# A change to a kernel

A Trainium2 kernel in Tile for eight cores. Each change is traced through the code before it is run; then its result is given, and at the end why.

## The inputs

From the reference program:

~~~python
D_MODEL = 1024
BATCH = 1
SEQ = 2048
DEPTH = 1
D_MIX = D_MODEL
MLSTM_HEADS = 4
MLSTM_DH = (D_MIX // 2) // MLSTM_HEADS
MLSTM_W = MLSTM_HEADS * MLSTM_DH
GLA_HEADS = 4
GLA_DV = (D_MIX // 2) // GLA_HEADS
GLA_DK = GLA_DV // 2
GLA_WV = GLA_HEADS * GLA_DV
GLA_WK = GLA_HEADS * GLA_DK
GLA_GATE_RANK = 16
GLA_GATE_NORM = 16.0
CONV_WIDTH = 4
MLSTM_CHUNK = 128
GLA_CHUNK = 64
D_PROJ = 4 * MLSTM_W + 2 * MLSTM_HEADS + 2 * GLA_WK + 2 * GLA_WV + GLA_GATE_RANK
N_GROUPS = 4
EXPERTS_PER_GROUP = 8
N_EXPERTS = N_GROUPS * EXPERTS_PER_GROUP
TOP_K = 2
D_EXPERT = D_MODEL // 2
MOE_BLOCK = 256
EPS = 1e-6
kernel_name = 'hymba_mlstm_gla_hmoe'
_drawn_inputs = setup_float32
def setup_float32(seed: int = 0) -> dict:
    key = jax.random.key(0)
    ks = jax.random.split(key, 20)
    f32 = jnp.float32
    nrm = lambda k, shape, scale: jax.random.normal(k, shape, f32) * scale
    x = jax.random.normal(ks[0], (BATCH, SEQ, D_MODEL), f32)
    norm_mix = 1.0 + nrm(ks[1], (DEPTH, D_MODEL), 0.02)
    w_in = nrm(ks[2], (DEPTH, D_MODEL, D_PROJ), D_MODEL ** -0.5)
    conv_w = nrm(ks[3], (DEPTH, CONV_WIDTH, 2 * MLSTM_W), CONV_WIDTH ** -0.5)
    conv_b = nrm(ks[4], (DEPTH, 2 * MLSTM_W), 0.02)
    i_bias = nrm(ks[5], (DEPTH, MLSTM_HEADS), 0.1)
    f_bias = jnp.linspace(3.0, 6.0, MLSTM_HEADS, dtype=f32)[None, :] + nrm(ks[6], (DEPTH, MLSTM_HEADS), 0.1)
    b_mlstm_gate = jnp.concatenate([i_bias, f_bias], axis=-1)
    w_gla_gate = nrm(ks[7], (DEPTH, GLA_GATE_RANK, GLA_WK), GLA_GATE_RANK ** -0.5)
    b_gla_gate = nrm(ks[8], (DEPTH, GLA_WK), 0.1)
    head_norm = 1.0 + nrm(ks[9], (DEPTH, D_MIX), 0.02)
    w_out = nrm(ks[10], (DEPTH, D_MIX, D_MODEL), D_MIX ** -0.5)
    norm_ffn = 1.0 + nrm(ks[11], (DEPTH, D_MODEL), 0.02)
    w_group = nrm(ks[12], (DEPTH, D_MODEL, N_GROUPS), D_MODEL ** -0.5)
    b_group = nrm(ks[13], (DEPTH, N_GROUPS), 0.01)
    w_expert = nrm(ks[14], (DEPTH, D_MODEL, N_EXPERTS), D_MODEL ** -0.5)
    b_expert = nrm(ks[15], (DEPTH, N_EXPERTS), 0.01)
    w_gu = nrm(ks[16], (DEPTH, N_EXPERTS, D_MODEL, 2 * D_EXPERT), D_MODEL ** -0.5)
    w_down = nrm(ks[17], (DEPTH, N_EXPERTS, D_EXPERT, D_MODEL), D_EXPERT ** -0.5)
    norm_final = 1.0 + nrm(ks[18], (D_MODEL,), 0.02)
    return {'x': x, 'norm_mix': norm_mix, 'w_in': w_in, 'conv_w': conv_w, 'conv_b': conv_b,
            'b_mlstm_gate': b_mlstm_gate, 'w_gla_gate': w_gla_gate, 'b_gla_gate': b_gla_gate,
            'head_norm': head_norm, 'w_out': w_out, 'norm_ffn': norm_ffn, 'w_group': w_group,
            'b_group': b_group, 'w_expert': w_expert, 'b_expert': b_expert, 'w_gu': w_gu,
            'w_down': w_down, 'norm_final': norm_final}
def setup_float32(seed=0):
    import zlib
    import numpy as np
    out = dict(_drawn_inputs(seed))
    spreads = {}
    factors = {'conv_b': 3.605,
     'head_norm': 2.688,
     'b_group': 22.474,
     'b_expert': 15.99,
     'norm_final': 8.417,
     'norm_ffn': 3.207}
    for name, (base, spread) in spreads.items():
        noise = np.random.default_rng([zlib.crc32(name.encode()), seed]).standard_normal(out[name].shape)
        drawn = base * np.exp(spread * noise) if base else spread * noise
        out[name] = jnp.asarray(drawn.astype(out[name].dtype))
    for name, factor in factors.items():
        out[name] = (out[name] * factor).astype(out[name].dtype)
    return out
def setup_inputs():
    return {k: jnp.asarray(v).astype(jnp.bfloat16) for k, v in setup_float32(0).items()}
~~~

## The kernel

This version passes the check below. Parts that the changes do not touch are left out, as marked.

~~~python
from contextlib import ExitStack
import ml_dtypes
import numpy as np
import concourse.bass as bass
import concourse.tile as tile
from concourse import mybir
BF = mybir.dt.bfloat16
F32 = mybir.dt.float32
I32 = mybir.dt.int32
ACT = mybir.ActivationFunctionType
OP = mybir.AluOpType
AX = mybir.AxisListType
GROUPS = [list(range(8))]
EPS = 1e-6
KS = 128 ** -0.5
SEG = [(h * 129, 129) for h in range(4)] + [(516, 128), (644, 128)]
STW = 772
def input_shard_spec():
    return {}
def _const(nc, name, arr):
    return nc.inline_tensor(np.ascontiguousarray(arr), name=name)
def kernel(tc, ins, outs, dbg=None):
    nc = tc.nc
    sync, act, vec, pool, pe = nc.sync, nc.scalar, nc.vector, nc.gpsimd, nc.tensor
# ... lines 25 to 27 left out
    cp = es.enter_context(tc.sbuf_pool(name="const", bufs=1))
    pp = es.enter_context(tc.psum_pool(name="ps", bufs=1))
    def ps_mm(shape, name, dtype=F32):
        return pp.tile(shape, dtype, tag="mm", bufs=4, name=name)
    def ps_tp(shape, name, dtype=BF):
        return pp.tile(shape, dtype, tag="tp", bufs=2, name=name)
    def ps_sm(shape, name, dtype=F32):
        return pp.tile(shape, dtype, tag="sm", bufs=2, name=name)
# ... lines 36 to 42 left out
    cb[:, 384:512] = 1.0
    cb[:, 512:640] = np.arange(128)[None, :]
    cb[:, 640:768] = (ii <= jj)
    cbd = _const(nc, "cbd", cb.astype(b16))
    ch = np.zeros((4, 1024), np.float32)
    for h in range(4):
        ch[h, h * 128:(h + 1) * 128] = -1.0
        ch[h, 512 + h * 128:512 + (h + 1) * 128] = 1.0
    chd = _const(nc, "chd", ch)
    pt = np.zeros((8, 128, 128), np.float32)
    for c in range(8):
        pt[c, :, 0:8] = np.arange(8) < c
        pt[c, :, 8:16] = np.arange(8) == c - 1
        pt[c, :, 16] = c > 0
        pt[c, :, 17] = np.arange(128)
        pt[c, :, 18] = 2048 + np.arange(128)
        pt[c, :, 20:28] = [0, 1, 16, 17, 32, 33, 48, 49]
        pt[c, :, 28:44] = [(k % 2) * 8 + k // 2 for k in range(16)]
        pt[c, :, 44:108] = np.tile(2048.0 * np.arange(4) - 8192.0, 16)
    ptd = _const(nc, "ptd", pt)
    cbt = cp.tile([128, 768], BF, name="cbt")
    cht = cp.tile([4, 1024], F32, name="cht")
    ptt = cp.tile([128, 128], F32, name="ptt")
    identf = cp.tile([128, 128], F32, name="identf")
    ident, negm, ustrict, ones_b, iota_b, causal = (cbt[:, i * 128:(i + 1) * 128] for i in range(6))
    mask_lt, onehot, pidpos = ptt[:, 0:8], ptt[:, 8:16], ptt[:, 16:17]
    p_col, dum_col, hitab, rowblk, ecode = ptt[:, 17:18], ptt[:, 18:19], ptt[:, 20:28], ptt[:, 28:44], ptt[:, 44:108]
    def selneg(h):
        return cht[:, h * 128:(h + 1) * 128]
    def selpos(h):
        return cht[:, 512 + h * 128:512 + (h + 1) * 128]
    def rsqrt(pool_, x, n, name):
        P = x.shape[0]
        y = pool_.tile([P, n], F32, name=name + "_y")
        t = pool_.tile([P, n], F32, name=name + "_t")
        vec.tensor_scalar(t[:].bitcast(I32), x.bitcast(I32), 1, None, OP.logical_shift_right)
        vec.tensor_scalar(y[:].bitcast(I32), t[:].bitcast(I32), -1.0, 1597463007.0, OP.mult, OP.add)
        for _ in range(3):
            vec.tensor_tensor(t[:], y[:], y[:], OP.mult)
            vec.scalar_tensor_tensor(t[:], t[:], -0.5, x, OP.mult, OP.mult)
            vec.scalar_tensor_tensor(y[:], t[:], 1.5, y[:], OP.add, OP.mult)
        return y
    x = ins["x"]
    xt = cp.tile([128, 2, 1024], BF, name="xt")
    ap_ = ExitStack()
    pw = ap_.enter_context(tc.sbuf_pool(name="phW", bufs=1, side="right"))
    ap2 = ExitStack()
    pa = ap2.enter_context(tc.sbuf_pool(name="phA", bufs=1, side="right"))
    w_in = ins["w_in"]
    gmix = pa.tile([128, 1024], BF, tag="gb", name="gmix")
    act.dma_start(gmix[:], ins["norm_mix"][0:1, :].to_broadcast([128, 1024]))
    act.dma_start(cbt[:], cbd[:, :])
    wg = pa.tile([128, 8, 96], BF, name="wg")
# ... lines 96 to 98 left out
    xh = pa.tile([3, 1024], BF, name="xh")
    sync.dma_start(xh[:], x[0, bass.ds((pid * 256 + 2045) % 2048, 3), :])
    sync.dma_start(ptt[:], ptd[bass.ds(pid, 1), :, :].rearrange("o p c -> (o p) c"))
    for (c0, n, o) in ((2048, 4, 0), (2052, 4, 32), (3592, 16, 64)):
        act.dma_start(wg[:, :, o:o + n], w_in[0, :, c0:c0 + n].rearrange("(k p) c -> p k c", p=128))
    prm = pa.tile([50, 128], BF, name="prm")
    act.dma_start(prm[0:32, :], ins["conv_w"][0].rearrange("i (b p) -> (i b) p", p=128))
    act.dma_start(prm[32:40, :], ins["conv_b"][0].rearrange("(b p) -> b p", p=128))
    act.dma_start(prm[40:42, :], ins["b_gla_gate"][0].rearrange("(b p) -> b p", p=128))
    act.dma_start(prm[42:50, :], ins["norm_ffn"][0].rearrange("(b p) -> b p", p=128))
    bg = pa.tile([36, 1], BF, name="bg")
    sync.dma_start(bg[0:4, :], ins["b_mlstm_gate"][0, 0:4].unsqueeze(1))
    sync.dma_start(bg[32:36, :], ins["b_mlstm_gate"][0, 4:8].unsqueeze(1))
    wgate_b = pa.tile([16, 256], BF, name="wgate_b")
    sync.dma_start(wgate_b[:], ins["w_gla_gate"][0])
    sync.dma_start(cht[:], chd[:, :])
    woff = dict(wqkg=0, wkm=8192, wqm=16384, wvm=24704, wvg=32896, wom=41088, wzg=49280)
    def load_w(name, c0, n):
        t = pw.tile([128, 8, n], BF, name=name, offset=woff[name])
        sync.dma_start(t[:], w_in[0, :, c0:c0 + n].rearrange("(k p) c -> p k c", p=128))
        return t
    wkm = load_w("wkm", 512, 512)
    wqm = load_w("wqm", 0, 512)
    wqkg = load_w("wqkg", 2056, 512)
    wvm = load_w("wvm", 1024, 512)
    wvg = load_w("wvg", 2568, 512)
    wom = load_w("wom", 1536, 512)
    wzg = load_w("wzg", 3080, 512)
    hn = pa.tile([128, 1024], BF, tag="gb", name="hn")
    sync.dma_start(hn[:], ins["head_norm"][0:1, :].to_broadcast([128, 1024]))
    wr_b = cp.tile([128, 8, 36], BF, name="wr_b")
    pool.dma_start(wr_b[:, :, 0:4], ins["w_group"][0].rearrange("(k p) c -> p k c", p=128))
    pool.dma_start(wr_b[:, :, 4:36], ins["w_expert"][0].rearrange("(k p) c -> p k c", p=128))
    rb = cp.tile([128, 36], BF, name="rb")
    pool.dma_start(rb[:, 0:4], ins["b_group"][0:1, :].to_broadcast([128, 4]))
    pool.dma_start(rb[:, 4:36], ins["b_expert"][0:1, :].to_broadcast([128, 32]))
    Xd = nc.dram_tensor("Xd", [2048, 1024], BF)
    Yd = nc.dram_tensor("Yd", [2176, 1024], BF)
    Od = nc.dram_tensor("Od", [2048, 1024], BF)
    zt = cp.tile([128, 256], BF, name="zt")
    pool.memset(zt[:], 0.0)
    wgu, wdn = [None] * 4, [None] * 4
    def load_gu(e, p_, gate=None, **kw):
        wgu[e] = p_.tile([128, 8, 1024], BF, name=f"wgu{e}", **kw)
        if gate is not None:
            vec.tensor_copy(wgu[e][0:1, 0, 0:1], gate)
        sync.dma_start(wgu[e][:], ins["w_gu"][0, bass.ds(pid + 8 * e, 1)].rearrange("o (k p) c -> p (o k) c", p=128))
    def load_dn(e, p_, gate=None, **kw):
        wdn[e] = p_.tile([128, 4, 1024], BF, name=f"wdn{e}", **kw)
        if gate is not None:
            vec.tensor_copy(wdn[e][0:1, 0, 0:1], gate)
        sync.dma_start(wdn[e][:], ins["w_down"][0, bass.ds(pid + 8 * e, 1)].rearrange("o (k p) c -> p (o k) c", p=128))
    load_gu(0, cp)
    w_out = pw.tile([128, 8, 1024], BF, name="w_out", offset=24704)
    sync.dma_start(w_out[:], ins["w_out"][0].rearrange("(k p) c -> p k c", p=128))
    for i in range(4):
        sync.dma_start(Yd[:, i * 256:(i + 1) * 256].rearrange("(b p) f -> p b f", p=128),
                       zt[:].unsqueeze(1).to_broadcast([128, 17, 256]))
    vec.tensor_copy(identf[:], ident)
    pr_ps = ps_tp([128, 50], "pr_ps")
    pe.transpose(pr_ps[:], prm[:], ident[0:50, 0:50])
    prc = cp.tile([128, 50], F32, name="prc")
    vec.tensor_copy(prc[:], pr_ps[:])
    bgf = pa.tile([36, 1], F32, name="bgf")
    vec.tensor_copy(bgf[0:4, :], bg[0:4, :])
    vec.tensor_scalar(bgf[32:36, :], bg[32:36, :], -1.0, None, OP.mult)
    nbgla = pa.tile([128, 2], F32, name="nbgla")
    vec.tensor_scalar(nbgla[:], prc[:, 40:42], -1.0, None, OP.mult)
    wgate = pa.tile([16, 256], F32, name="wgate")
    vec.tensor_copy(wgate[:], wgate_b[:])
    wr = cp.tile([128, 8, 36], F32, name="wr")
    vec.tensor_tensor(wr[:], wr_b[:], prc[:, 42:50].unsqueeze(2).to_broadcast([128, 8, 36]), OP.mult)
    xT = [pa.tile([128, 8, 260], BF, tag=f"xT{i}", name=f"xT{i}") for i in range(2)]
    ssx = pa.tile([128, 3], F32, name="ssx")
    vec.memset(ssx[:], 1.0)
    scr = pa.tile([128, 1024], BF, tag="jk", name="scr")
    act.activation(scr[:], xt[:, 0, :], ACT.Square, accum_out=ssx[:, 0:1])
    scv = pa.tile([128, 1024], F32, tag="f1k", bufs=2, name="scv")
# ... lines 177 to 181 left out
    for b in range(3):
        P = 128 if b < 2 else 3
        src = xt[:, b, :] if b < 2 else xh[:]
        xn = pa.tile([128, 1024], F32, tag="f1k", bufs=2, name="xn")
        xs = [pa.tile([128, 1024], BF, tag=f"xs{i}", bufs=1, name=f"xs{i}") for i in range(2)]
# ... lines 187 to 189 left out
        for i in range(2):
            W = 128 if b < 2 else 4
# ... lines 192 to 197 left out
            else:
                vec.tensor_copy(xT[i][:, :, o0:o0 + P], tp[:, :, 0:P])
    def proj_T(ps, w, c0, M, n0, n1):
        for i in range(2):
            for k in range(8):
                pe.matmul(ps, lhsT=w[:, k, c0:c0 + M], rhs=xT[i][:, k, n0:n1],
                          start=(i == 0 and k == 0), stop=(i == 1 and k == 7))
    def proj_tok(ps, w, b):
        for i in range(2):
            for k in range(8):
                pe.matmul(ps, lhsT=xT[i][:, k, 3 + 128 * b:131 + 128 * b], rhs=w[:, k, :],
                          start=(i == 0 and k == 0), stop=(i == 1 and k == 7))
    psg = ps_mm([96, 256], "psg")
    proj_T(psg[:], wg, 0, 96, 3, 259)
    rgT = pa.tile([16, 256], F32, name="rgT")
    act.copy(rgT[:], psg[64:80, :])
    cs = pa.tile([4, 256], F32, name="cs")
    spf = pa.tile([128, 256], F32, tag="t256", bufs=2, name="spf")[0:4, :]
    act.activation(spf, psg[32:36, :], ACT.Softplus, bias=bgf[32:36, :], scale=-1.0)
    vec.tensor_tensor_scan(cs[:], spf, spf, 0.0, OP.add, OP.bypass)
    gt = pa.tile([128, 256], F32, name="gt")
# ... lines 219 to 221 left out
    p1 = pa.tile([128, 4], F32, name="p1")
# ... lines 223 to 225 left out
    Pc = pa.tile([128, 2, 256], F32, name="Pc")
    for pr in range(2):
        psl = ps_mm([128, 256], "psl")
        pe.matmul(psl[:], lhsT=wgate[:, pr * 128:(pr + 1) * 128], rhs=rgT[:], start=True, stop=True)
        sp = pa.tile([128, 256], F32, tag="t256", bufs=2, name="sp")
        act.activation(sp[:], psl[:], ACT.Softplus, bias=nbgla[:, pr:pr + 1], scale=-1.0)
        vec.tensor_tensor_scan(Pc[:, pr, :], sp[:], sp[:], 0.0, OP.add, OP.bypass)
        vec.tensor_copy(p1[:, pr:pr + 1], Pc[:, pr, 255:256])
    r1 = pa.tile([128, 8, 4], F32, name="r1")
    with tc.collective(replica_groups=GROUPS, shared_outs=[r1[:]], sems=1) as cc:
        (rv,) = cc.sems
        n = cc.remote_dma_broadcast_einops(r1[:], p1[:], remote_sem=rv, repeat="R p f -> S p R f")
        cc.wait_inc(rv, n, acquire=[r1[:]])
    mmv = pa.tile([4, 8], F32, name="mmv")
    Gc = pa.tile([4, 8], F32, name="Gc")
    zz = pa.tile([4, 8], F32, name="zz")
    j8 = pa.tile([128, 8], F32, name="j8")
    m_in = pa.tile([4, 1], F32, name="m_in")
    zc = pa.tile([4, 1], F32, name="zc")
    vec.tensor_tensor_scan(mmv[:], r1[0:4, :, 3], r1[0:4, :, 2], 0.0, OP.max, OP.add)
    vec.tensor_tensor_scan(Gc[:], r1[0:4, :, 2], r1[0:4, :, 2], 0.0, OP.add, OP.bypass)
    vec.tensor_tensor(zz[:], mmv[:], Gc[:], OP.subtract)
    vec.scalar_tensor_tensor(j8[0:4, :], mmv[:], 1.0, onehot[0:4, :], OP.mult, OP.mult, accum_out=m_in[:])
    vec.scalar_tensor_tensor(j8[0:4, :], zz[:], 1.0, onehot[0:4, :], OP.mult, OP.mult, accum_out=zc[:])
    vec.tensor_scalar(zz[:], zz[:], zc[:], 0.0, OP.subtract, OP.min)
    act.activation(zz[:], zz[:], ACT.Exp)
    vec.tensor_tensor(zz[:], zz[:], mask_lt[0:4, :], OP.mult)
# ... lines 253 to 255 left out
    wB = pa.tile([128, 6, 8], F32, name="wB")
    vec.tensor_copy(wB[:, 0:4, :], wBp[:])
    PG = pa.tile([128, 2, 8], F32, name="PG")
    PGc = pa.tile([128, 2], F32, name="PGc")
# ... lines 260 to 265 left out
    Mr = pa.tile([4, 256], F32, name="Mr")
    vec.tensor_tensor_scan(Mr[:], arow, arow, m_in[:], OP.max, OP.bypass)
    tmpr = pa.tile([128, 256], F32, tag="t256", bufs=2, name="tmpr")[0:4, :]
# ... lines 269 to 271 left out
    nMe = pa.tile([4, 1], F32, name="nMe")
    vec.tensor_scalar(nMe[:], Mr[:, 255:256], -1.0, None, OP.mult)
    act.activation(gt[96:100, :], arow, ACT.Exp, bias=nMe[:])
    gT = pa.tile([128, 2, 4, 4], F32, name="gT")
# ... lines 276 to 281 left out
    qkT = pa.tile([128, 8, 256], F32, name="qkT")
    for cbk in (4, 5, 6, 7, 0, 1, 2, 3):
# ... lines 284 to 286 left out
        u = pa.tile([128, 259], F32, tag="u", bufs=2, name="u")
        act.copy(u[:], psu[:])
        c = pa.tile([128, 256], F32, tag="t256", bufs=2, name="c")
# ... lines 290 to 294 left out
    qe = pa.tile([128, 2, 256], F32, name="qe")
    q0 = pa.tile([128, 2, 256], F32, name="q0")
    q2 = pa.tile([128, 2, 128], F32, name="q2")
    ke = pa.tile([128, 2, 256], F32, name="ke")
    kd = pa.tile([128, 2, 256], F32, name="kd")
    sc16 = pa.tile([128, 2, 2], F32, name="sc16")
# ... lines 301 to 303 left out
    nsc16 = pa.tile([128, 2, 2], F32, name="nsc16")
    vec.tensor_scalar(nsc16[:], sc16[:], -1.0, None, OP.mult)
    for pr in range(2):
        d = pa.tile([128, 256], F32, tag="t256", bufs=2, name="d")
# ... lines 308 to 311 left out
        E = pa.tile([128, 5, 256], F32, tag="E", bufs=1, name="E")
# ... lines 313 to 328 left out
    v1 = pa.tile([128, 2, 4, 129], F32, name="v1")
    vec.memset(v1[:, :, :, 128:129], 1.0)
    vg = pa.tile([128, 2, 512], F32, name="vg")
# ... lines 332 to 339 left out
    st = pa.tile([128, STW], F32, tag="st", name="st")
    for h in range(4):
        psC = ps_mm([128, 129], "psC")
        for b in range(2):
            kt = ps_sm([128, 128], "kt")
            pe.transpose(kt[:], qkT[:, 4 + h, b * 128:(b + 1) * 128], identf)
            kw = pa.tile([128, 128], F32, tag="kw", bufs=3, name="kw")
# ... lines 347 to 349 left out
    S0 = pa.tile([128, 2, 128], F32, name="S0")
    dec = pa.tile([128, 2], F32, name="dec")
# ... lines 352 to 354 left out
    for pr in range(2):
        for b in range(2):
            kt = ps_sm([128, 128], "kt")
            pe.transpose(kt[:], kd[:, pr, b * 128:(b + 1) * 128], identf)
            kk = pa.tile([128, 128], F32, tag="kw", bufs=3, name="kk")
# ... lines 360 to 371 left out
    r2 = pw.tile([128, 8, STW], F32, name="r2", offset=0)
    with tc.collective(replica_groups=GROUPS, shared_outs=[r2[:]], sems=1) as cc:
        (rv,) = cc.sems
        n = cc.remote_dma_broadcast_einops(r2[:], st[:], remote_sem=rv, repeat="R p f -> S p R f")
        cc.wait_inc(rv, n, acquire=[r2[:]])
    nm = pa.tile([128, 2, 4, 129], F32, name="nm")
    ng = pa.tile([128, 2, 4, 128], F32, name="ng")
    for h in range(4):
        Sts = []
        for sc in range(2):
# ... lines 382 to 386 left out
            Dt = pa.tile([128, 256], F32, tag="Dt", bufs=2, name="Dt")
# ... lines 388 to 390 left out
            St = pa.tile([128, 256], F32, tag=f"St{sc}", bufs=2, name="St")
# ... lines 392 to 399 left out
    for gh in range(4):
        pr, r0 = gh // 2, (gh % 2) * 64
        for c in range(2):
# ... lines 403 to 405 left out
            At = pa.tile([128, 128], F32, tag="At", bufs=2, name="At")
# ... lines 407 to 412 left out
    Cin = pa.tile([128, STW], F32, tag="st", name="Cin")
# ... lines 414 to 421 left out
    g1 = pa.tile([128, 2, 1024], F32, name="g1")
    for c in range(2):
        for gi, w in enumerate((wom, wzg)):
            psv = ps_mm([128, 512], "psv")
            proj_tok(psv[:], w, c)
            gg = pa.tile([128, 512], F32, tag="gg", bufs=2, name="gg")
# ... lines 428 to 441 left out
    load_gu(2, pw, offset=41088)
    load_gu(1, pw, offset=0)
    load_dn(0, pw, offset=16384)
    h_ = cp.tile([128, 2, 1024], F32, name="h_")
    ssh = cp.tile([128, 2], F32, name="ssh")
    rsh = cp.tile([128, 2], F32, name="rsh")
    wdr = cp.tile([128, 16, 4], F32, name="wdr")
    wd = cp.tile([128, 8, 2, 4], F32, name="wd")
    lg = cp.tile([128, 2, 36], F32, name="lg")
    cx = ExitStack()
    cc = cx.enter_context(tc.collective(replica_groups=GROUPS, shared_outs=[wdr[:], Xd[:, :]], sems=3))
    sx = cc.sems
    nx = []
    gffn = pa.tile([128, 1024], BF, tag="gb", name="gffn")
    sync.dma_start(gffn[:], ins["norm_ffn"][0:1, :].to_broadcast([128, 1024]))
    for c in range(2):
        sq = pa.tile([128, 8, 128], F32, tag="f1k", bufs=2, name="sq")
        act.activation(sq[:, 0:4, :], nm[:, c, :, 0:128], ACT.Square)
        act.activation(sq[:, 4:8, :], ng[:, c, :, :], ACT.Square)
        ms = pa.tile([128, 8], F32, tag="ms", bufs=2, name="ms")
        vec.tensor_reduce(ms[:], sq[:], AX.X, OP.add)
        rr = pa.tile([128, 8], F32, tag="rr", bufs=2, name="rr")
# ... lines 464 to 472 left out
        y = pa.tile([128, 1024], F32, tag="f1k", bufs=2, name="y")
# ... lines 474 to 477 left out
        ys = [pa.tile([128, 1024], BF, tag=f"xs{i}" if c == 0 else f"ys{i}", bufs=1, name=f"ys{i}") for i in range(2)]
        act.copy(ys[0][:], y[:])
        vec.tensor_tensor(ys[1][:], y[:], ys[0][:], OP.subtract)
        yT = [pa.tile([128, 8, 260], BF, tag=f"xT{i}", name=f"yT{i}") if c else pa.tile([128, 8, 128], BF, name=f"yT{i}") for i in range(2)]
        for i in range(2):
# ... lines 483 to 485 left out
            if i == 0:
                act.copy(yT[i][:, :, 0:128], tp[:])
            else:
                vec.tensor_copy(yT[i][:, :, 0:128], tp[:])
        for nn in range(2):
            pso = ps_mm([128, 512], "pso")
            for i in range(2):
                for k in range(8):
                    pe.matmul(pso[:], lhsT=yT[i][:, k, 0:128], rhs=w_out[:, k, nn * 512:(nn + 1) * 512],
                              start=(i == 0 and k == 0), stop=(i == 1 and k == 7))
            vec.tensor_tensor(h_[:, c, nn * 512:(nn + 1) * 512], pso[:], xt[:, c, nn * 512:(nn + 1) * 512], OP.add)
        scr2 = pa.tile([128, 1024], BF, tag="jk", name="scr2")
        act.activation(scr2[:], h_[:, c, :], ACT.Square, accum_out=ssh[:, c:c + 1])
        sv = pa.tile([128, 1], F32, tag="sv", bufs=2, name="sv")
        vec.tensor_scalar(sv[:], ssh[:, c:c + 1], 1.0 / 1024, EPS, OP.mult, OP.add)
        rv_ = rsqrt(pa, sv[:], 1, f"rsh{c}")
        vec.tensor_copy(rsh[:, c:c + 1], rv_[:])
        vec.scalar_tensor_tensor(xt[:, c, :], h_[:, c, :], rsh[:, c:c + 1], gffn[:], OP.mult, OP.mult)
        nx.append(cc.remote_dma_broadcast_einops(Xd[c * 1024:(c + 1) * 1024, :].rearrange("(r p) f -> p r f", p=128),
                                                 xt[:, c, :], remote_sem=sx[c], repeat="R p f -> S p R f"))
        hT = pa.tile([128, 8, 128], F32, tag="f1k", bufs=2, name="hT")
        for half in range(2):
            tp = ps_mm([128, 4, 128], "htp")
            for k in range(4):
                kk = half * 4 + k
                pe.transpose(tp[:, k, :], h_[:, c, kk * 128:(kk + 1) * 128], identf[:])
            (act.copy if half == 0 else vec.tensor_copy)(hT[:, half * 4:half * 4 + 4, :], tp[:])
        psl = ps_sm([128, 36], "pslg")
        for k in range(8):
            pe.matmul(psl[:], lhsT=hT[:, k, :], rhs=wr[:, k, :], start=(k == 0), stop=(k == 7))
        vec.scalar_tensor_tensor(lg[:, c, :], psl[:], rsh[:, c:c + 1], rb[:], OP.mult, OP.add)
    dbg("h_", h_[:])
    gm = pa.tile([128, 2], F32, name="gm")
    vec.tensor_reduce(gm[:], lg[:, :, 0:4], AX.X, OP.max)
    ge = pa.tile([128, 2, 4], F32, name="ge")
    oh4 = pa.tile([128, 2, 4], F32, name="oh4")
    oc4 = pa.tile([128, 2, 4], F32, name="oc4")
# ... lines 523 to 528 left out
    gex = pa.tile([128, 2, 4], F32, name="gex")
    act.activation(gex[:], ge[:], ACT.Exp)
    gs = pa.tile([128, 2], F32, name="gs")
    vec.tensor_reduce(gs[:], gex[:], AX.X, OP.add)
    em = pa.tile([128, 2, 32], F32, name="em")
# ... lines 534 to 536 left out
    t8 = pa.tile([128, 2, 8], F32, name="t8")
    sel = pa.tile([128, 2, 32], F32, name="sel")
    sec = pa.tile([128, 2, 32], F32, name="sec")
    ee = pa.tile([128, 2, 32], F32, name="ee")
    es_ = pa.tile([128, 2], F32, name="es_")
# ... lines 542 to 552 left out
    vec.reciprocal(es_[:], es_[:])
    vec.tensor_tensor(wd[:].rearrange("p s b g -> p b g s"), ee[:].rearrange("p b (g s) -> p b g s", g=4),
                      es_[:].unsqueeze(2).unsqueeze(3).to_broadcast([128, 2, 4, 8]), OP.mult)
    dbg("wd", wd[:])
    n2 = cc.remote_dma_broadcast_einops(wdr[:].rearrange("p (r b) e -> p r (b e)", r=8),
                                        wd[:].rearrange("p s b g -> p s (b g)"), remote_sem=sx[2],
                                        rearrange="R p S e -> S p R e")
    cc.wait_inc(sx[2], n2, acquire=[wdr[:]])
    cc.wait_inc(sx[0], nx[0], acquire=[Xd[0:1024, :]])
    cc.wait_inc(sx[1], nx[1], acquire=[Xd[1024:2048, :]])
    load_gu(3, pw, offset=24704, gate=wd[0:1, 0, 0, 0:1])
    cx.close()
    ap2.close()
    eb = ExitStack()
    pb = eb.enter_context(tc.sbuf_pool(name="phB", bufs=1, side="right", reuse_waits="tile"))
    for e in (1, 2, 3):
        load_dn(e, pb, gate=wd[0:1, 0, 0, 0:1])
    gfin = pb.tile([128, 1024], BF, name="gfin")
    sync.dma_start(gfin[:], ins["norm_final"][:].unsqueeze(0).to_broadcast([128, 1024]))
    wv = wdr[:].rearrange("p k e -> p (k e)")
    m01 = pb.tile([128, 64], BF, name="m01")
    vec.tensor_scalar(m01[:], wv, 0.0, None, OP.is_gt)
    cm = pb.tile([128, 16, 4], F32, name="cm")
    m3 = m01[:].rearrange("p (k e) -> p k e", e=4)
    for e in range(4):
        vec.tensor_tensor_scan(cm[:, :, e], m3[:, :, e], m3[:, :, e], 0.0, OP.add, OP.bypass)
    cmx = pb.tile([128, 64], BF, name="cmx")
    vec.tensor_tensor(cmx[:], cm[:].rearrange("p k e -> p (k e)"), m01[:], OP.subtract)
    pos = ps_sm([128, 64], "pos")
    pe.matmul(pos[:], lhsT=ustrict, rhs=m01[:], start=True, stop=False)
    pe.matmul(pos[:], lhsT=ones_b, rhs=cmx[:], start=False, stop=True)
    slot = pb.tile([128, 64], F32, name="slot")
    vec.tensor_tensor(slot[:], pos[:], ecode, OP.add)
    vec.tensor_tensor(slot[:], slot[:], m01[:], OP.mult)
    code = pb.tile([128, 16], F32, name="code")
    vec.tensor_reduce(code[:], slot[:].rearrange("p (k e) -> p k e", e=4), AX.X, OP.add)
    ci = pb.tile([128, 16], I32, name="ci")
    vec.tensor_scalar(ci[:], code[:], 8192.0, None, OP.add)
    li = pb.tile([128, 2, 16], I32, name="li")
    vec.tensor_scalar(li[:, 0, :], ci[:], 127, None, OP.bitwise_and)
    vec.tensor_scalar(li[:, 1, :], ci[:], 7, None, OP.logical_shift_right)
    lf = pb.tile([128, 2, 16], F32, name="lf")
    vec.tensor_copy(lf[:], li[:])
    ohl = pb.tile([128, 16, 128], BF, name="ohl")
    vb = pb.tile([128, 16, 5], BF, name="vb")
    wt = pb.tile([128, 16], F32, name="wt")
# ... lines 599 to 606 left out
    def block_info(tab, nb, sfx):
        ohh = pb.tile([128, 16, nb], BF, name="ohh" + sfx)
        vec.tensor_tensor(ohh[:], lf[:, 1, :].unsqueeze(2).to_broadcast([128, 16, nb]),
                          tab.unsqueeze(1).to_broadcast([128, 16, nb]), OP.is_equal)
        rhs = pb.tile([128, 16, nb, 5], BF, name="rhs" + sfx)
        vec.tensor_tensor(rhs[:], vb[:].unsqueeze(2).to_broadcast([128, 16, nb, 5]),
                          ohh[:].unsqueeze(3).to_broadcast([128, 16, nb, 5]), OP.mult)
        inf = ps_sm([128, nb, 5], "inf" + sfx)
        for k in range(16):
            pe.matmul(inf[:], lhsT=ohl[:, k, :], rhs=rhs[:, k, :, :], start=(k == 0), stop=(k == 15))
        inv = pb.tile([128, nb, 5], F32, name="inv" + sfx)
        vec.tensor_copy(inv[:], inf[:])
        t = pb.tile([128, 3, nb], F32, name="tinf" + sfx)
        ix = pb.tile([128, 2, nb], I32, name="ix" + sfx)
        vec.scalar_tensor_tensor(t[:, 0, :], inv[:, :, 0], 128.0, inv[:, :, 1], OP.mult, OP.add)
        vec.tensor_copy(ix[:, 0, :], t[:, 0, :])
        vec.tensor_scalar(t[:, 1, :], inv[:, :, 4], -1.0, -1.0, OP.mult, OP.subtract)
        vec.scalar_tensor_tensor(t[:, 1, :], t[:, 1, :], dum_col, t[:, 0, :], OP.mult, OP.add)
        vec.tensor_copy(ix[:, 1, :], t[:, 1, :])
        vec.tensor_tensor(t[:, 2, :], inv[:, :, 2], inv[:, :, 3], OP.add)
        return ix, t
    def gather(dst, ix, b):
        pool.indirect_dma_start(out=dst, out_offset=None, in_=Xd[:, :],
                                in_offset=bass.IndirectOffsetOnAxis(ap=ix[:, 0, b:b + 1], axis=0))
    def expert(e, nh, ix, t, b0, sfx, bufs):
        W = nh * 128
        xg = pb.tile([128, nh, 1024], BF, tag="xg" + sfx, bufs=bufs, name="xg")
        for hf in range(nh):
            gather(xg[:, hf, :], ix, b0 + hf)
        xgT = pb.tile([128, 8, W], BF, tag="xgT" + sfx, bufs=bufs, name="xgT")
        for hf in range(nh):
            tp = ps_tp([128, 8, 128], "gtp2")
            for k in range(8):
                pe.transpose(tp[:, k, :], xg[:, hf, k * 128:(k + 1) * 128], ident)
            (act.copy if hf == 0 else vec.tensor_copy)(xgT[:, :, hf * 128:(hf + 1) * 128], tp[:])
        aT_ = pb.tile([128, 4, W], BF, tag="actT" + sfx, bufs=bufs, name="actT")
        for fb in range(4):
            psg_ = ps_mm([128, 2, W], "psgu")
            for gu in range(2):
                f0 = gu * 512 + fb * 128
                for k in range(8):
                    pe.matmul(psg_[:, gu, :], lhsT=wgu[e][:, k, f0:f0 + 128], rhs=xgT[:, k, :],
                              start=(k == 0), stop=(k == 7))
            sg = pb.tile([128, W], F32, tag="sg" + sfx, bufs=bufs, name="sg")
            act.activation(sg[:], psg_[:, 0, :], ACT.Silu)
            vec.tensor_tensor(aT_[:, fb, :], sg[:], psg_[:, 1, :], OP.mult)
        for hf in range(nh):
            yy = pb.tile([128, 1024], BF, tag="yy" + sfx, bufs=bufs, name="yy")
            for nn in range(2):
                psd = ps_mm([128, 512], "psd")
                for fb in range(4):
                    pe.matmul(psd[:], lhsT=aT_[:, fb, hf * 128:(hf + 1) * 128], rhs=wdn[e][:, fb, nn * 512:(nn + 1) * 512],
                              start=(fb == 0), stop=(fb == 3))
                if nn == 0:
                    act.activation(yy[:, 0:512], psd[:], ACT.Copy, scale=t[:, 2, b0 + hf:b0 + hf + 1])
                else:
                    vec.tensor_scalar(yy[:, 512:1024], psd[:], t[:, 2, b0 + hf:b0 + hf + 1], None, OP.mult)
            pool.indirect_dma_start(out=Yd[:, :], out_offset=bass.IndirectOffsetOnAxis(ap=ix[:, 1, b0 + hf:b0 + hf + 1], axis=0),
                                    in_=yy[:], in_offset=None)
    ix0, t0 = block_info(hitab, 8, "")
    tot = ps_sm([128, 4], "tot")
    totb = pb.tile([128, 4], BF, name="totb")
    vec.tensor_copy(totb[:], cm[:, 15, :])
    pe.matmul(tot[:], lhsT=ones_b, rhs=totb[:], start=True, stop=True)
    nmax = pb.tile([128, 1], F32, name="nmax")
    vec.tensor_reduce(nmax[:], tot[:], AX.X, OP.max)
    vec.tensor_scalar(nmax[:], nmax[:], 129.0, 0.0, OP.subtract, OP.max)
    nov = pb.tile([128, 1], I32, name="nov")
    vec.tensor_copy(nov[:], nmax[:])
    vec.tensor_scalar(nov[:], nov[:], 7, None, OP.logical_shift_right)
    yr = [pb.tile([128, 8, 1024], BF, name=f"yr{c}") for c in range(2)]
    for e in range(4):
        expert(e, 2, ix0, t0, 2 * e, "", 2)
    tab = pb.tile([128, 4], F32, name="tab")
    vec.tensor_scalar(tab[:], hitab.rearrange("p (g two) -> p g two", two=2)[:, :, 0], 2.0, None, OP.add)
    rov = nc.values_load(nov[0:1, 0:1], min_val=0, max_val=14)
    with tc.If(rov > 0):
        with tc.For_i(0, rov, 1):
            ixo, to = block_info(tab[:], 4, "o")
            vec.tensor_scalar(tab[:], tab[:], 1.0, None, OP.add)
            for e in range(4):
                expert(e, 1, ixo, to, e, "o", 1)
    ssf = pb.tile([128, 2], F32, name="ssf")
    with tc.collective(replica_groups=GROUPS, shared_outs=[yr[0][:], yr[1][:], Od[:, :]], sems=4) as cc:
        sy = cc.sems
        ny = [cc.remote_dma_broadcast_einops(yr[c][:], Yd[c * 1024:(c + 1) * 1024, :].rearrange("(s p) f -> s p f", p=128),
                                             remote_sem=sy[c], rearrange="R S p f -> S p R f") for c in range(2)]
        no = []
        for c in range(2):
            cc.wait_inc(sy[c], ny[c], acquire=[yr[c][:]])
            for nn in range(2):
                psy = ps_mm([128, 512], "psy")
                for r in range(8):
                    pe.matmul(psy[:], lhsT=ident, rhs=yr[c][:, r, nn * 512:(nn + 1) * 512], start=(r == 0), stop=(r == 7))
                vec.tensor_tensor(h_[:, c, nn * 512:(nn + 1) * 512], psy[:], h_[:, c, nn * 512:(nn + 1) * 512], OP.add)
            scr3 = pb.tile([128, 1024], BF, tag="yy", bufs=2, name="scr3")
            act.activation(scr3[:], h_[:, c, :], ACT.Square, accum_out=ssf[:, c:c + 1])
            vec.tensor_scalar(ssf[:, c:c + 1], ssf[:, c:c + 1], 1.0 / 1024, EPS, OP.mult, OP.add)
            rsf = rsqrt(pb, ssf[:, c:c + 1], 1, f"rsf{c}")
            vec.scalar_tensor_tensor(xt[:, c, :], h_[:, c, :], rsf[:], gfin[:], OP.mult, OP.mult)
            no.append(cc.remote_dma_broadcast_einops(Od[c * 1024:(c + 1) * 1024, :].rearrange("(r p) f -> p r f", p=128),
                                                     xt[:, c, :], remote_sem=sy[2 + c], repeat="R p f -> S p R f"))
        for c in range(2):
            cc.wait_inc(sy[2 + c], no[c], acquire=[Od[c * 1024:(c + 1) * 1024, :]])
            sync.dma_start(out[0].rearrange("(r b p) d -> b r p d", b=2, p=128)[c],
                           Od[c * 1024:(c + 1) * 1024, :].rearrange("(r p) d -> r p d", p=128))
    eb.close()
    ap_.close()
    es.close()
~~~

## The check

Each version is built for the chip and then run in the instruction-level simulator with its race detector on. The run must end, and the outputs must be finite and agree with the reference within bounds. A version can fail by a data race, a semaphore race, a deadlock, NaN or inf, wrong values, a read of memory that it has not written, or a refusal by the build. The simulator fills memory that was never written with NaN and refuses most reads of bytes that still belong to an earlier tile. Tile gives a tile its slot at its first write; tiles of one tag take their slots in the order in which the code first writes them, while other ready work may be reordered; a deadlock over slots is found when the kernel is built. The race detector takes semaphore waits and drains, with what follows from them, as order. Queue order serves between TensorE's matmuls and transposes, except in the row-tile case below; on another engine it does not order a compute instruction's write after an earlier compute instruction's read, whatever the distance. It also counts as data races, when nothing orders them, two engines on one PSUM bank and 32-partition quadrant, reads included; two matmuls from different row tiles of one tiling mode into one bank and quadrant; and two Pool instructions in which different Q7 cores both read or both write the same 16 partitions, the cores being counted from each operand's start partition. A wait on an engine's compute instruction covers its earlier compute instructions. Most reads of SBUF or PSUM bytes last written under another tensor's name are refused, padding included.

## Change 1, to the kernel above

~~~diff
--- before.py
+++ after.py
@@ -71,13 +71,13 @@
         return cht[:, h * 128:(h + 1) * 128]
     def selpos(h):
         return cht[:, 512 + h * 128:512 + (h + 1) * 128]
-    def rsqrt(pool_, x, n, name):
+    def rsqrt(pool_, x, n, name, it=3):
         P = x.shape[0]
         y = pool_.tile([P, n], F32, name=name + "_y")
         t = pool_.tile([P, n], F32, name=name + "_t")
         vec.tensor_scalar(t[:].bitcast(I32), x.bitcast(I32), 1, None, OP.logical_shift_right)
         vec.tensor_scalar(y[:].bitcast(I32), t[:].bitcast(I32), -1.0, 1597463007.0, OP.mult, OP.add)
-        for _ in range(3):
+        for _ in range(it):
             vec.tensor_tensor(t[:], y[:], y[:], OP.mult)
             vec.scalar_tensor_tensor(t[:], t[:], -0.5, x, OP.mult, OP.mult)
             vec.scalar_tensor_tensor(y[:], t[:], 1.5, y[:], OP.add, OP.mult)
@@ -113,8 +113,10 @@
     sync.dma_start(wgate_b[:], ins["w_gla_gate"][0])
     sync.dma_start(cht[:], chd[:, :])
     woff = dict(wqkg=0, wkm=8192, wqm=16384, wvm=24704, wvg=32896, wom=41088, wzg=49280)
-    def load_w(name, c0, n):
+    def load_w(name, c0, n, gate=None):
         t = pw.tile([128, 8, n], BF, name=name, offset=woff[name])
+        if gate is not None:
+            vec.tensor_copy(t[0:1, 0, 0:1], gate)
         sync.dma_start(t[:], w_in[0, :, c0:c0 + n].rearrange("(k p) c -> p k c", p=128))
         return t
     wkm = load_w("wkm", 512, 512)
@@ -122,8 +124,6 @@
     wqkg = load_w("wqkg", 2056, 512)
     wvm = load_w("wvm", 1024, 512)
     wvg = load_w("wvg", 2568, 512)
-    wom = load_w("wom", 1536, 512)
-    wzg = load_w("wzg", 3080, 512)
     hn = pa.tile([128, 1024], BF, tag="gb", name="hn")
     sync.dma_start(hn[:], ins["head_norm"][0:1, :].to_broadcast([128, 1024]))
     wr_b = cp.tile([128, 8, 36], BF, name="wr_b")
@@ -134,26 +134,19 @@
     pool.dma_start(rb[:, 4:36], ins["b_expert"][0:1, :].to_broadcast([128, 32]))
     Xd = nc.dram_tensor("Xd", [2048, 1024], BF)
     Yd = nc.dram_tensor("Yd", [2176, 1024], BF)
-    Od = nc.dram_tensor("Od", [2048, 1024], BF)
     zt = cp.tile([128, 256], BF, name="zt")
     pool.memset(zt[:], 0.0)
     wgu, wdn = [None] * 4, [None] * 4
     def load_gu(e, p_, gate=None, **kw):
         wgu[e] = p_.tile([128, 8, 1024], BF, name=f"wgu{e}", **kw)
         if gate is not None:
-            vec.tensor_copy(wgu[e][0:1, 0, 0:1], gate)
+            (pool if gate.dtype == BF else vec).tensor_copy(wgu[e][0:1, 0, 0:1], gate)
         sync.dma_start(wgu[e][:], ins["w_gu"][0, bass.ds(pid + 8 * e, 1)].rearrange("o (k p) c -> p (o k) c", p=128))
     def load_dn(e, p_, gate=None, **kw):
         wdn[e] = p_.tile([128, 4, 1024], BF, name=f"wdn{e}", **kw)
         if gate is not None:
-            vec.tensor_copy(wdn[e][0:1, 0, 0:1], gate)
+            (pool if gate.dtype == BF else vec).tensor_copy(wdn[e][0:1, 0, 0:1], gate)
         sync.dma_start(wdn[e][:], ins["w_down"][0, bass.ds(pid + 8 * e, 1)].rearrange("o (k p) c -> p (o k) c", p=128))
-    load_gu(0, cp)
-    w_out = pw.tile([128, 8, 1024], BF, name="w_out", offset=24704)
-    sync.dma_start(w_out[:], ins["w_out"][0].rearrange("(k p) c -> p k c", p=128))
-    for i in range(4):
-        sync.dma_start(Yd[:, i * 256:(i + 1) * 256].rearrange("(b p) f -> p b f", p=128),
-                       zt[:].unsqueeze(1).to_broadcast([128, 17, 256]))
     vec.tensor_copy(identf[:], ident)
     pr_ps = ps_tp([128, 50], "pr_ps")
     pe.transpose(pr_ps[:], prm[:], ident[0:50, 0:50])
@@ -236,6 +229,15 @@
         (rv,) = cc.sems
         n = cc.remote_dma_broadcast_einops(r1[:], p1[:], remote_sem=rv, repeat="R p f -> S p R f")
         cc.wait_inc(rv, n, acquire=[r1[:]])
+    wom = load_w("wom", 1536, 512, gate=r1[0:1, 0, 0:1])
+    wzg = load_w("wzg", 3080, 512, gate=r1[0:1, 0, 0:1])
+    load_gu(0, cp, gate=r1[0:1, 0, 0:1])
+    vec.scalar_tensor_tensor(zt[:], zt[:], 0.0, r1[:, 0, 0:1].to_broadcast([128, 256]), OP.mult, OP.bypass)
+    w_out = pw.tile([128, 8, 1024], BF, name="w_out", offset=24704)
+    sync.dma_start(w_out[:], ins["w_out"][0].rearrange("(k p) c -> p k c", p=128))
+    for i in range(4):
+        sync.dma_start(Yd[:, i * 256:(i + 1) * 256].rearrange("(b p) f -> p b f", p=128),
+                       zt[:].unsqueeze(1).to_broadcast([128, 17, 256]))
     mmv = pa.tile([4, 8], F32, name="mmv")
     Gc = pa.tile([4, 8], F32, name="Gc")
     zz = pa.tile([4, 8], F32, name="zz")
@@ -498,12 +500,12 @@
         act.activation(scr2[:], h_[:, c, :], ACT.Square, accum_out=ssh[:, c:c + 1])
         sv = pa.tile([128, 1], F32, tag="sv", bufs=2, name="sv")
         vec.tensor_scalar(sv[:], ssh[:, c:c + 1], 1.0 / 1024, EPS, OP.mult, OP.add)
-        rv_ = rsqrt(pa, sv[:], 1, f"rsh{c}")
+        rv_ = rsqrt(pa, sv[:], 1, f"rsh{c}", 2)
         vec.tensor_copy(rsh[:, c:c + 1], rv_[:])
         vec.scalar_tensor_tensor(xt[:, c, :], h_[:, c, :], rsh[:, c:c + 1], gffn[:], OP.mult, OP.mult)
         nx.append(cc.remote_dma_broadcast_einops(Xd[c * 1024:(c + 1) * 1024, :].rearrange("(r p) f -> p r f", p=128),
                                                  xt[:, c, :], remote_sem=sx[c], repeat="R p f -> S p R f"))
-        hT = pa.tile([128, 8, 128], F32, tag="f1k", bufs=2, name="hT")
+        hT = pa.tile([128, 5, 256], F32, tag="E", bufs=1, name="hT")[:].rearrange("p a (b c) -> p (a b) c", b=2)
         for half in range(2):
             tp = ps_mm([128, 4, 128], "htp")
             for k in range(4):
@@ -560,15 +562,11 @@
     cc.wait_inc(sx[2], n2, acquire=[wdr[:]])
     cc.wait_inc(sx[0], nx[0], acquire=[Xd[0:1024, :]])
     cc.wait_inc(sx[1], nx[1], acquire=[Xd[1024:2048, :]])
-    load_gu(3, pw, offset=24704, gate=wd[0:1, 0, 0, 0:1])
     cx.close()
     ap2.close()
     eb = ExitStack()
     pb = eb.enter_context(tc.sbuf_pool(name="phB", bufs=1, side="right", reuse_waits="tile"))
-    for e in (1, 2, 3):
-        load_dn(e, pb, gate=wd[0:1, 0, 0, 0:1])
     gfin = pb.tile([128, 1024], BF, name="gfin")
-    sync.dma_start(gfin[:], ins["norm_final"][:].unsqueeze(0).to_broadcast([128, 1024]))
     wv = wdr[:].rearrange("p k e -> p (k e)")
     m01 = pb.tile([128, 64], BF, name="m01")
     vec.tensor_scalar(m01[:], wv, 0.0, None, OP.is_gt)
@@ -628,11 +626,16 @@
     def gather(dst, ix, b):
         pool.indirect_dma_start(out=dst, out_offset=None, in_=Xd[:, :],
                                 in_offset=bass.IndirectOffsetOnAxis(ap=ix[:, 0, b:b + 1], axis=0))
-    def expert(e, nh, ix, t, b0, sfx, bufs):
+    def expert(e, nh, ix, t, b0, sfx, bufs, scat=None):
         W = nh * 128
         xg = pb.tile([128, nh, 1024], BF, tag="xg" + sfx, bufs=bufs, name="xg")
         for hf in range(nh):
             gather(xg[:, hf, :], ix, b0 + hf)
+        if e == 0 and nh == 2:
+            for ee_ in (1, 2, 3):
+                load_dn(ee_, pb, gate=xg[0:1, 1, 0:1])
+            load_gu(3, pw, offset=24704, gate=xg[0:1, 1, 0:1])
+            sync.dma_start(gfin[:], ins["norm_final"][:].unsqueeze(0).to_broadcast([128, 1024]))
         xgT = pb.tile([128, 8, W], BF, tag="xgT" + sfx, bufs=bufs, name="xgT")
         for hf in range(nh):
             tp = ps_tp([128, 8, 128], "gtp2")
@@ -661,8 +664,12 @@
                     act.activation(yy[:, 0:512], psd[:], ACT.Copy, scale=t[:, 2, b0 + hf:b0 + hf + 1])
                 else:
                     vec.tensor_scalar(yy[:, 512:1024], psd[:], t[:, 2, b0 + hf:b0 + hf + 1], None, OP.mult)
-            pool.indirect_dma_start(out=Yd[:, :], out_offset=bass.IndirectOffsetOnAxis(ap=ix[:, 1, b0 + hf:b0 + hf + 1], axis=0),
-                                    in_=yy[:], in_offset=None)
+            si_ = pool.indirect_dma_start(out=Yd[:, :], out_offset=bass.IndirectOffsetOnAxis(ap=ix[:, 1, b0 + hf:b0 + hf + 1], axis=0),
+                                          in_=yy[:], in_offset=None)
+            for other in scat or ():
+                tc.declare_no_dep(si_.ins, other.ins, reason="a token has at most one slot on a core")
+            if scat is not None:
+                scat.append(si_)
     ix0, t0 = block_info(hitab, 8, "")
     tot = ps_sm([128, 4], "tot")
     totb = pb.tile([128, 4], BF, name="totb")
@@ -675,8 +682,9 @@
     vec.tensor_copy(nov[:], nmax[:])
     vec.tensor_scalar(nov[:], nov[:], 7, None, OP.logical_shift_right)
     yr = [pb.tile([128, 8, 1024], BF, name=f"yr{c}") for c in range(2)]
+    scat = []
     for e in range(4):
-        expert(e, 2, ix0, t0, 2 * e, "", 2)
+        expert(e, 2, ix0, t0, 2 * e, "", 2, scat)
     tab = pb.tile([128, 4], F32, name="tab")
     vec.tensor_scalar(tab[:], hitab.rearrange("p (g two) -> p g two", two=2)[:, :, 0], 2.0, None, OP.add)
     rov = nc.values_load(nov[0:1, 0:1], min_val=0, max_val=14)
@@ -687,29 +695,29 @@
             for e in range(4):
                 expert(e, 1, ixo, to, e, "o", 1)
     ssf = pb.tile([128, 2], F32, name="ssf")
-    with tc.collective(replica_groups=GROUPS, shared_outs=[yr[0][:], yr[1][:], Od[:, :]], sems=4) as cc:
+    with tc.collective(replica_groups=GROUPS, shared_outs=[yr[0][:], yr[1][:], wgu[0][:], wgu[1][:]], sems=4) as cc:
         sy = cc.sems
         ny = [cc.remote_dma_broadcast_einops(yr[c][:], Yd[c * 1024:(c + 1) * 1024, :].rearrange("(s p) f -> s p f", p=128),
                                              remote_sem=sy[c], rearrange="R S p f -> S p R f") for c in range(2)]
         no = []
         for c in range(2):
             cc.wait_inc(sy[c], ny[c], acquire=[yr[c][:]])
-            for nn in range(2):
-                psy = ps_mm([128, 512], "psy")
-                for r in range(8):
-                    pe.matmul(psy[:], lhsT=ident, rhs=yr[c][:, r, nn * 512:(nn + 1) * 512], start=(r == 0), stop=(r == 7))
-                vec.tensor_tensor(h_[:, c, nn * 512:(nn + 1) * 512], psy[:], h_[:, c, nn * 512:(nn + 1) * 512], OP.add)
+            psy = ps_mm([128, 512], "psy")
+            for r in range(8):
+                pe.matmul(psy[:], lhsT=ident, rhs=yr[c][:, r, 0:512], start=(r == 0), stop=(r == 7))
+            for w_ in (4, 2, 1):
+                vec.tensor_tensor(yr[c][:, 0:w_, 512:1024], yr[c][:, 0:w_, 512:1024], yr[c][:, w_:2 * w_, 512:1024], OP.add)
+            vec.tensor_tensor(h_[:, c, 512:1024], yr[c][:, 0, 512:1024], h_[:, c, 512:1024], OP.add)
+            vec.tensor_tensor(h_[:, c, 0:512], psy[:], h_[:, c, 0:512], OP.add)
             scr3 = pb.tile([128, 1024], BF, tag="yy", bufs=2, name="scr3")
             act.activation(scr3[:], h_[:, c, :], ACT.Square, accum_out=ssf[:, c:c + 1])
             vec.tensor_scalar(ssf[:, c:c + 1], ssf[:, c:c + 1], 1.0 / 1024, EPS, OP.mult, OP.add)
-            rsf = rsqrt(pb, ssf[:, c:c + 1], 1, f"rsf{c}")
+            rsf = rsqrt(pb, ssf[:, c:c + 1], 1, f"rsf{c}", 2)
             vec.scalar_tensor_tensor(xt[:, c, :], h_[:, c, :], rsf[:], gfin[:], OP.mult, OP.mult)
-            no.append(cc.remote_dma_broadcast_einops(Od[c * 1024:(c + 1) * 1024, :].rearrange("(r p) f -> p r f", p=128),
-                                                     xt[:, c, :], remote_sem=sy[2 + c], repeat="R p f -> S p R f"))
+            no.append(cc.remote_dma_broadcast_einops(wgu[c][:], xt[:, c, :], remote_sem=sy[2 + c], repeat="R p f -> S p R f"))
         for c in range(2):
-            cc.wait_inc(sy[2 + c], no[c], acquire=[Od[c * 1024:(c + 1) * 1024, :]])
-            sync.dma_start(out[0].rearrange("(r b p) d -> b r p d", b=2, p=128)[c],
-                           Od[c * 1024:(c + 1) * 1024, :].rearrange("(r p) d -> r p d", p=128))
+            cc.wait_inc(sy[2 + c], no[c], acquire=[wgu[c][:]])
+            sync.dma_start(out[0].rearrange("(r b p) d -> b p r d", b=2, p=128)[c], wgu[c][:])
     eb.close()
     ap_.close()
     es.close()
~~~

### Trace

1. Hunks in order.
 - `rsqrt` gains `it=3`. Two calls now use 2.
 - `load_w` gains `gate`. The `wom` and `wzg` loads leave the early list.
 - `Od` is removed. `load_gu`/`load_dn` choose Pool for a BF gate, else Vector.
 - The `wgu0`, `w_out` and `Yd` zero loads move behind the r1 collective. `zt` is rewritten on Vector from `r1`.
 - `hT` moves from tag "f1k" to tag "E".
 - `wgu3`, `wdn1..3` and `gfin` loads move into `expert(0, 2, ...)`, all but `gfin` gated on `xg`.
 - Scatters into `Yd` are pairwise declared free of dependence.
 - The final collective shares `wgu[0]`, `wgu[1]` instead of `Od`. Half of the `yr` sum moves from TensorE to Vector. The output DMA reads `wgu[c]`.

2. `rsqrt` with two iterations. The bit-trick seed is within about 3.4%. One Newton step leaves about 1.75e-3, and two leave about 5e-6, as the error goes to 1.5·e². The constant 1597463007.0 rounds in fp32 by at most 64 units of the last places, far below the seed's error. A bf16 output has a step near 4e-3. The router logits also scale by `rsh`, by one common factor per token before the bias, and a relative 5e-6 can only flip a near tie. Values hold.

3. `load_w("wom", ..., gate=r1[0:1, 0, 0:1])`. Shapes: `t[0:1, 0, 0:1]` is [1,1], and the gate is [1,1] F32, so a Vector cast to BF in SBUF is legal. `r1` is written by the broadcast and released by `cc.wait_inc(rv, n, acquire=[r1[:]])` just above. The DMA then covers all of `t`. Offsets 41088 and 49280 with 8192 bytes each end at 57472; no earlier tile shown uses those bytes. First readers of `wom`/`wzg` are the `proj_tok` calls in the `g1` loop, later in the code. Closed.

4. `load_gu(0, cp, gate=r1...)`: `gate.dtype` is F32, so Vector is taken. The first reader of `wgu[0]` is expert 0. Closed.

5. `zt`: Pool memset 0, then `scalar_tensor_tensor(zt, zt, 0.0, r1 broadcast, mult, bypass)`. Could this put r1's value in `zt`? Most scans in the kernel use `OP.bypass` as second operator to keep the first result (`Mr` is a running max of `arow`), so the result is 0·0 = 0. `r1[:, 0, 0:1]` is column 0 of `p1`, written on all 128 partitions by `vec.tensor_copy(p1[:, pr:pr + 1], Pc[:, pr, 255:256])`. Both inputs start at partition 0, so the quadrant hazard of two-input Vector instructions does not arise. `Yd` gets zeros.

6. `w_out` at 24704, 16384 bytes, ends at 41088 and covers `wvm` (24704) and `wvg` (32896). Its first write precedes in code the reads of those for `v1`, `vg`. Is this a new cycle? The write must wait for readers that do not depend on `w_out`: `v1` and `vg` come from `xT` and `wvm`/`wvg`. The next four DMAs need only `zt` and other ready work may be reordered, so no cycle is formed by the move. `wgu2` at 41088 covers exactly `wom`+`wzg`, after the `g1` loop. No cycle.

7. `hT` as tag "E": [128,5,256] F32, the same 5120 bytes as `E`. The view "p a (b c) -> p (a b) c" gives [128,10,128]; the code writes blocks 0..7 and reads 0..7. With one slot, c=1 waits for the eight logits matmuls of c=0, which need only `hT`, `wr` and PSUM. The earlier `E` users precede. Closed, and "f1k" loses a user.

8. Loads in `expert(0, 2, ...)`. The gate `xg[0:1, 1, 0:1]` is BF, [1,1], written by the second gather. Pool copies one SBUF element at partition 0 into SBUF: no PSUM, and every copy is on Q7 core 0 only, so different cores do not meet. `wdn[1..3]` are first read in experts 1..3, `wgu[3]` in expert 3. In the overflow loop `nh` is 1, so the branch runs once. `wgu3` at 24704 replaces `w_out`, whose last reader is the `pso` loop, upstream of the gathers. `gfin` is read only at the end. Closed.

9. Scatters. Eight run, two per expert, each writing 128 rows of `Yd` at `ix[:, 1, ...]`. Real tokens: the two chosen experts lie in one group, and a core holds expert `pid + 8*e`, one of each group, so a token has at most one slot on a core. Real rows are disjoint.

10. Empty slots: `t[:, 1, :]` adds `dum_col` = 2048+p where the occupancy is 0. Can two scatters write the same dummy row? Mean load is 2048·2/32 = 128 per expert, so an expert below 128 leaves some p empty in its first block and its second block empty throughout; row 2048+p is then written twice. `yy` has two slots, so scatter n+2 follows scatter n through slot reuse; neighbours n and n+1 have no such link. The Trainium skill says that two DMAs through one engine are not ordered, so on the chip these writes are unordered.

11. Does that do harm to values? An empty slot has all-zero `inv`, so `ix[:, 0]` is 0 (row 0 of `Xd`, finite) and `t[:, 2]` is 0. Both writers put zeros, and rows 2048 and up are never read: the sends take `Yd[c * 1024:(c + 1) * 1024, :]`. The values are safe. What is left is whether the detector reports a declared pair; the printed code does not settle it. The declaration covers only scatter pairs, so the edges to the zero fill and the sends are not removed by it.

12. Final collective. `wgu[0]` is in `cp` and `wgu[1]` in `pw` at offset 0: the same address on each core. Could a peer write while this core's expert matmuls still read? Both are named in `shared_outs`, as `yr` and `r2` are, and every local reader, overflow loop included, is earlier in the code. The destination [128,8,1024] matches "S p R f" from `xt[:, c, :]`, as with `r1`. Semaphores are `sy[2 + c]`, one per stream.

13. `yr` tree: w_=4 adds blocks 4..7 to 0..3, w_=2 adds 2..3, w_=1 adds block 1. Output and first input coincide exactly. The columns 512:1024 are disjoint from TensorE's 0:512. A token has at most two nonzero terms among eight cores, so BF rounds a sum about once. `psy` is one bank, read by Vector after its group.

14. Output: "(r b p) d -> b p r d" at [c] is [128,8,1024], row 256r+128c+p, matching core r's `xt`. All bytes of `wgu[c]` are written by the eight peers before `wait_inc` ends.

15. Weighing. Moves, gates, views and the new destination all close. The one open place is the pairwise-declared scatters, whose dummy rows 2048+p meet with equal zeros and are never read. A race report there (B) is the main risk, since nothing printed orders neighbours; the explicit declaration on precisely those pairs makes a pass somewhat likelier. Otherwise the riskiest new access, remote writes into `wgu[c]`, is closed by `shared_outs` and `acquire=[wgu[c][:]]`.

Verdict before the run: it passes the check (chance of passing: 60 in 100).

### Result

The version failed with a data race.

~~~text
concourse.bass_interp.WorkerRaceCondition: Worker process crashed during simulation: 1 (exit code 1), 2 (exit code 1), 3 (exit code 1), 4 (exit code 1), 5 (exit code 1), 6 (exit code 1), 7 (exit code 1), 8 (exit code 1)
Worker 1 raised bass_rust.RaceCondition: Single-core race (core 0)
WRITE(Yd) without proper synchronization with prior op WRITE(Yd) that updates DMASW2_88 to 32, but this WRITE only waited on DMASW2_88 >= 16. Both are SDMA packets (numbered per (queue, engine) ring, over the whole run, in the order their producers registered them): prior is packet #10 on SWDGE queue 0 (qPoolDynamic) engine 7; current is packet #12 on SWDGE queue 0 (qPoolDynamic) engine 7: same ring (engine 7), but no packet from #10 up to (not including) #12 carries DMB or WB, and a bit on the later packet itself orders nothing before it. Remedy: DMB or WB on the earlier packet (or one betwee [cut]
Prior Instruction I-1760 :  PL DMACopy wait:S[Activation_88]>=103 out=[dt.bfloat16@Yd_set:[[1024, 2176], [1, 1024]]] in=[dt.bfloat16@yy_1745_set:[[1024, 128], [1, 1024]], dt.int32@ix_1604_set+8:[[16, 128], [1, 1]], R[Pool_last_index_1758]] queue=qPoolDynamic mode=Copy oob_is_err=True cce_op=AluOpType.bypass single_packet=False ant_dge_precooked=False  update:S[DMASW2_88]+=16 layer=timed_kernel
Current Instruction I-1776 :  PL DMACopy wait:S[Activation_88]>=104 out=[dt.bfloat16@Yd_set:[[1024, 2176], [1, 1024]]] in=[dt.bfloat16@yy_1761_set:[[1024, 128], [1, 1024]], dt.int32@ix_1604_set+9:[[16, 128], [1, 1]], R[Pool_last_index_1774]] queue=qPoolDynamic mode=Copy oob_is_err=True cce_op=AluOpType.bypass single_packet=False ant_dge_precooked=False  update:S[DMASW4_88]+=16 layer=timed_kernel
~~~

## Trying a fix

Step 10 found it. I-1760 and I-1776 take `ix+8` and `ix+9`, blocks 0 and 1 of expert 0; both write `Yd` row 2048+p where both are empty. The declaration leaves I-1776 waiting `DMASW2_88` >= 16, not 32. Step 11's equal zeros order nothing; blocks need separate dummy rows.

~~~diff
--- before.py
+++ after.py
@@ -60,4 +60,5 @@
         pt[c, :, 28:44] = [(k % 2) * 8 + k // 2 for k in range(16)]
         pt[c, :, 44:108] = np.tile(2048.0 * np.arange(4) - 8192.0, 16)
+        pt[c, :, 108:116] = 2048 + 128 * np.arange(8)[None, :] + np.arange(128)[:, None]
     ptd = _const(nc, "ptd", pt)
     cbt = cp.tile([128, 768], BF, name="cbt")
@@ -134,5 +135,5 @@
     pool.dma_start(rb[:, 4:36], ins["b_expert"][0:1, :].to_broadcast([128, 32]))
     Xd = nc.dram_tensor("Xd", [2048, 1024], BF)
-    Yd = nc.dram_tensor("Yd", [2176, 1024], BF)
+    Yd = nc.dram_tensor("Yd", [3072, 1024], BF)
     zt = cp.tile([128, 256], BF, name="zt")
     pool.memset(zt[:], 0.0)
@@ -237,6 +238,6 @@
     sync.dma_start(w_out[:], ins["w_out"][0].rearrange("(k p) c -> p k c", p=128))
     for i in range(4):
-        sync.dma_start(Yd[:, i * 256:(i + 1) * 256].rearrange("(b p) f -> p b f", p=128),
-                       zt[:].unsqueeze(1).to_broadcast([128, 17, 256]))
+        sync.dma_start(Yd[0:2048, i * 256:(i + 1) * 256].rearrange("(b p) f -> p b f", p=128),
+                       zt[:].unsqueeze(1).to_broadcast([128, 16, 256]))
     mmv = pa.tile([4, 8], F32, name="mmv")
     Gc = pa.tile([4, 8], F32, name="Gc")
@@ -620,5 +621,6 @@
         vec.tensor_copy(ix[:, 0, :], t[:, 0, :])
         vec.tensor_scalar(t[:, 1, :], inv[:, :, 4], -1.0, -1.0, OP.mult, OP.subtract)
-        vec.scalar_tensor_tensor(t[:, 1, :], t[:, 1, :], dum_col, t[:, 0, :], OP.mult, OP.add)
+        vec.tensor_tensor(t[:, 1, :], t[:, 1, :], ptt[:, 108:108 + nb], OP.mult)
+        vec.tensor_tensor(t[:, 1, :], t[:, 1, :], t[:, 0, :], OP.add)
         vec.tensor_copy(ix[:, 1, :], t[:, 1, :])
         vec.tensor_tensor(t[:, 2, :], inv[:, :, 2], inv[:, :, 3], OP.add)
~~~

Block b now sends empty slot p to row 2048+128b+p, at most 3071, exact in fp32, so the eight declared scatters share no row and real rows stay disjoint. The dummy rows are never read and need no zero fill. Overflow scatters reuse some of them but are not declared free. The risk is a detector that counts the whole `Yd` operand, or declarations that also lose an edge from earlier scatters to the sends; the first report fits row-level tracking, so a pass is likelier. Chance of passing: 72 in 100.

The patched version passed the check.

The pass confirms that separate dummy rows per block let the declared scatters stand without a report; the patched version was not run on a chip. The patch cures the fault and adds no order: the declarations stay and are now true of the dummy rows too. It gives up no part of the change; it adds a larger `Yd` and one more Vector instruction per `block_info`. The smaller zero fill was not tested alone. No other printed place needs mending.

## Why change 1 failed

The check takes semaphore waits and drains, with what follows from them, as order; it exempts neither equal bytes nor rows that nobody reads. Within one ring, a write after an earlier write is not ordered.

Before the change the same duplicate dummy rows stood, but Tile ordered each scatter behind the earlier one. The reason given in `tc.declare_no_dep` covers real tokens, not dummies.

On a chip the two DMAs are also unordered by the Trainium skill's DMA page, but both write zeros (scale `t[:, 2]` is 0) into rows that the sends never read, so only the checker objects (not run).

The trace in hindsight. Step 10 reached the cause: "row 2048+p is then written twice", with no link between neighbours. The error is in steps 11 and 15. Step 11 turned to values and left open "whether the detector reports a declared pair"; step 15 then counted "the explicit declaration on precisely those pairs" toward a pass. That a declaration counts as order was assumed, although `tc.declare_no_dep` adds neither a wait nor a drain; it takes the wait away.

Step 14 is loose: `cc.wait_inc` does not itself wait; the output DMA waits, because it reads the acquired `wgu[c]`. The offsets ending at 41088 and 57472 and the Newton errors recount correctly.

To carry over. When a change declares indirect scatters independent, check that their destination rows are distinct, dummy rows of empty slots included, or that something else orders the writes that share a row. The declaration removes the wait, and the detector still reports an unordered overlap even where both write zeros that nobody reads.
